# A change to a kernel

A Trainium2 kernel in Tile. Each change is traced through the code before it is run; then its result is given, and at the end why.

## The inputs

From the reference program:

~~~python
D_MODEL = 1024
BATCH = 1
SEQ = 512
DEPTH = 2
CHUNK = 64
Q_BLOCK = 128
PLE_DIM = 256
MLA_HEADS = 4
MLA_NOPE = 64
MLA_ROPE = 32
MLA_V = 64
MLA_Q_RANK = 192
MLA_KV_RANK = 128
ROPE_THETA = 10000.0
DIFF_HEADS = 4
DIFF_QK = 64
DIFF_V = 2 * DIFF_QK
SB_HEADS = 4
SB_D = 64
REL_BUCKETS = 32
REL_MAX_DIST = 128
N_EXPERTS = 16
N_GROUPS = 4
EXPERTS_PER_GROUP = N_EXPERTS // N_GROUPS
TOP_K = 2
D_EXPERT = 512
MLA_IN = MLA_Q_RANK + MLA_KV_RANK + MLA_ROPE
DIFF_IN = 2 * DIFF_HEADS * 2 * DIFF_QK + DIFF_HEADS * DIFF_V
SB_IN = 3 * SB_HEADS * SB_D
D_IN = MLA_IN + DIFF_IN + SB_IN
D_MIX = MLA_HEADS * MLA_V + DIFF_HEADS * DIFF_V + SB_HEADS * SB_D
DEEPNORM_ALPHA = (2 * DEPTH) ** 0.25
DEEPNORM_BETA = (8 * DEPTH) ** -0.25
EPS = 1e-5
NEG_INF = -1e30
kernel_name = "hybrid_chunk_causal_mla_diff_stickbreak_moe"
~~~

The reference program's inputs, by name, type and shape:

~~~text
x: float32 [1, 512, 1024]
p: float32 [2, 1, 512, 256]
positions: int32 [1, 512]
w_in: float32 [2, 1024, 2656]
mla_q_norm: float32 [2, 192]
mla_w_uq: float32 [2, 192, 384]
mla_kv_norm: float32 [2, 128]
mla_w_ukv: float32 [2, 128, 512]
diff_lambda_q1: float32 [2, 64]
diff_lambda_k1: float32 [2, 64]
diff_lambda_q2: float32 [2, 64]
diff_lambda_k2: float32 [2, 64]
diff_subln: float32 [2, 128]
rel_bias: float32 [32, 4]
w_o: float32 [2, 1024, 1024]
ln1_g: float32 [2, 1024]
ln1_b: float32 [2, 1024]
router_w: float32 [1024, 16]
router_b: float32 [16]
w_gate: float32 [2, 16, 1024, 512]
w_up: float32 [2, 16, 1024, 512]
w_down: float32 [2, 16, 512, 1024]
ple_proj: float32 [2, 256, 1024]
ple_gate: float32 [2, 1024, 1024]
ln2_g: float32 [2, 1024]
ln2_b: float32 [2, 1024]
~~~

## The kernel

This version passes the check below. Parts that the changes do not touch are left out, as marked.

~~~python
import math
from contextlib import ExitStack
from fractions import Fraction
import concourse.bass as bass
import concourse.tile as tile
from concourse import mybir
from concourse._compat import with_exitstack
F32 = mybir.dt.float32
F32R = mybir.dt.float32r
BF = mybir.dt.bfloat16
I32 = mybir.dt.int32
U32 = mybir.dt.uint32
AF = mybir.ActivationFunctionType
OP = mybir.AluOpType
AX = mybir.AxisListType
NEG = -1e30
EPS = 1e-5
L, S, D, NT = 2, 512, 1024, 4
NE, DE = 16, 512
ALPHA = (2 * L) ** 0.25
LINE = 640
CAP = 112
B_AT = (1152, 512, 768, 0)
STEPS = [(None, 15), (-90, 14), (-63, 13), (-45, 12), (-31, 11), (-22, 10), (-15, 9), (-11, 8), (-7, 7), (-6, 6),
         (-5, 5), (-4, 4), (-3, 3), (-2, 2), (-1, 1), (0, 0), (1, 17), (2, 18), (3, 19), (4, 20), (5, 21), (6, 22),
         (7, 23), (8, 24), (12, 25), (16, 26), (23, 27), (32, 28), (46, 29), (64, 30), (91, 31)]
C_ID, C_IOTA = 0, 128
C_COL = 256
# ... lines 29 to 31 left out
C_KEEP = C_T8 + 8
C_STRICT, C_CHUNK, C_TRI = C_KEEP, C_KEEP + 128, C_KEEP + 192
C_ALL = C_TRI + 128
# ... lines 35 to 55 left out
TWO_PI = 2 * Fraction("3.14159265358979323846264338327950288419716939937510582")
def parts(x):
    out = []
    for bits in (9, 21, 48):
        v = Fraction(round(x * 2 ** bits), 2 ** bits)
        out.append(float(v))
        x -= v
    return out
def residue(w):
    x = Fraction(2) ** w
    return x - round(x / TWO_PI) * TWO_PI
@with_exitstack
def tile_kernel(ctx, tc, A, out):
    nc = tc.nc
    V, SC, PE, G = nc.vector, nc.scalar, nc.tensor, nc.gpsimd
    f32 = lambda ap: ap.bitcast(F32)
    one = ctx.enter_context(tc.tile_pool(name="one", bufs=1))
    w2 = ctx.enter_context(tc.tile_pool(name="w2", bufs=5))
    w4 = ctx.enter_context(tc.tile_pool(name="w4", bufs=4))
    sm = ctx.enter_context(tc.tile_pool(name="sm", bufs=4))
    ps = ctx.enter_context(tc.tile_pool(name="ps", bufs=2, space=bass.MemoryType.PSUM))
    dr = ctx.enter_context(tc.tile_pool(name="dr", bufs=1, space=bass.MemoryType.DRAM))
    FLEX = (10, 13)
    MRING = [(4, 6), (14, 15), (5, 7)]
    TEMP = 11
    LAST = 8
    TPOS = 3
    SLOTS = [i for i in range(15) if i not in (*FLEX, TEMP, LAST)]
    RA = one.tile([128, len(SLOTS), 2048], F32R, name="RA")
    NRAW = 3
    RAW = one.tile([128, NRAW, 2048], F32, name="RAW")
    VB = one.tile([128, 4096], F32, name="VB")
    CT = one.tile([128, C_KEEP], F32, name="CT")
    IDB = one.tile([128, 128], BF, name="IDB")
    STB = one.tile([128, 128], BF, name="STB")
    CHB = one.tile([128, 64], BF, name="CHB")
    IOB = one.tile([128, 128], BF, name="IOB")
    TRB = one.tile([128, 128], BF, name="TRB")
    ONB = one.tile([128, 128], BF, name="ONB")
    ONF = one.tile([128, 128], F32, name="ONF")
    MLA_FIRST = (3, 2)
    MLA_REST = "a1 a0 n3 n2 n1 t3 l3 n0 t2 l2 t1 l1 t0 l0"
    FETCHED = (("u", 0, 0), ("u", 0, 1), ("d", 0, 0))
    LAST_RING = [(14, 12), (5, 7), (0, 2), (1, 3), (4, 6)]
    ON_POOL = (0,)
    HALF = one.tile([128, 8], F32, name="HALF")
    lnp = ctx.enter_context(tc.tile_pool(name="lnp", bufs=1))
    RW = one.tile([128, 8, 32], F32R, name="RW")
    RB = one.tile([128, 16], F32, name="RB")
    ID = CT[:, C_ID:C_ID + 128]
    col = lambda k: CT[:, k:k + 1]
    bias_d = dr.tile([4, 128, 1280], F32, name="bias_d")
    row_d = dr.tile([4, LINE], F32, name="row_d")
    line_d = dr.tile([4, 128, LINE], F32, name="line_d")
    tab_d = dr.tile([3, 16, 512], F32, name="tab_d")
    h1_d = [dr.tile([S, D], F32, name=f"h1_{i}") for i in range(L)]
    h2_d = [dr.tile([S, D], F32, name=f"h2_{i}") for i in range(L)]
    ov_d = [dr.tile([2, 4, NE, 128], I32, name=f"ov_{i}") for i in range(L)]
    y_d = [dr.tile([S, D], F32, name=f"y_{i}") for i in range(L)]
    def acc(tag="mm"):
        return ps.tile([128, 512], F32, tag=tag, name=tag)
    def trp():
        return ps.tile([128, 4, 128], F32, tag="tr", name="trp")
    def after(later, earlier, wait=mybir.DependencyClass.NoSync):
        for e in earlier:
            tc.add_manual_dep(later.ins, e.ins.name, mybir.DependencyInfo(wait, mybir.DependencyReason.DATA),
                              reason="order")
    def hint(label):
        E = mybir.EngineType
        tc.mark_branch_hint_location(label, "LikelyTaken", engines=[E.PE, E.DVE, E.Activation, E.Pool, E.SP])
    def R(slot, off, n, k=None):
        ap = (RA[:, SLOTS.index(slot)] if slot in SLOTS else state[f"slot{slot}"])[:, off:off + n]
        return ap.rearrange("p (k n) -> p k n", k=k) if k else ap
    def bc(src, n):
        return bass.AP(tensor=src.tensor, offset=src.offset, ap=[[0, 128], [1, n]])
    def column(src, n):
        return bass.AP(tensor=src.tensor, offset=src.offset, ap=[[1, n], [1, 1]])
    k1024 = lambda t: t.rearrange("p (k c) -> p k c", c=1024)
    k512 = lambda t: t.rearrange("p (k c) -> p k c", c=512)
    k256 = lambda t: t.rearrange("p (k c) -> p k c", c=256)
    tsl = lambda t: slice(t * 128, (t + 1) * 128)
    def take(name, dtype, tag="LN"):
        state[name] = lnp.tile([128, 2048], dtype, name=name, tag=tag)
    state = {"ring": [0, 1, 2], "hold": [], "first": [], "copies": [], "log": []}
    take("LN", F32)
    def raw_chunk(pieces, n):
        i = state["ring"].pop(0)
        state["ring"].append(i)
        t = (RAW[:, i] if i < NRAW else state[f"raw{i}"])[:, :n]
        for view, src in pieces:
            d = nc.sync.dma_start(view(t), src)
            state["last_load"] = d
            if state["hold"]:
                after(d, state["hold"], mybir.DependencyClass.Sync)
        return t
    def split(src, hi, lo, scale=None):
        if scale is None:
            return [SC.copy(hi, src), V.tensor_sub(lo, src, f32(hi))]
        return [SC.activation(hi, src, AF.Copy, scale=scale),
                V.scalar_tensor_tensor(lo, src, scale, f32(hi), op0=OP.mult, op1=OP.subtract)]
    def convert(raw, pair, n):
        hi, lo = R(pair[0], 0, n), R(pair[1], 0, n)
        for a in range(0, n, 1024):
            b = min(n, a + 1024)
            cast = SC.copy(hi[:, a:b], raw[:, a:b])
            after(cast, state["copies"])
            state["subs"] = [V.tensor_sub(lo[:, a:b], raw[:, a:b], f32(hi[:, a:b]))]
            after(state["subs"][0], state["first"])
            state["log"].append((cast, state["subs"][0]))
        return hi, lo
    def chunk512(src, pair):
        hi, lo = convert(raw_chunk([(k512, src)], 2048), pair, 2048)
        return k512(hi), k512(lo)
    def mm3(o, sh, sl, mh, ml, start, stop):
        PE.matmul(o, sh, mh, start=start, stop=False)
        PE.matmul(o, sh, ml, start=False, stop=False)
        return PE.matmul(o, sl, mh, start=False, stop=stop)
    HS = (0, 1, 2, 3)
    def hT(part, k):
        return R(HS[2 * part + k // 4], (k % 4) * 512, 512)
    def rows_to_T(row, t, tags=("tr", "tr"), behind=()):
        subs, his = [], []
        for g in range(2):
            p = acc(tags[g]).rearrange("p (j n) -> p j n", j=4)
            for j in range(4):
                after(PE.transpose(p[:, j], row[:, tsl(4 * g + j)], ID), behind)
            hi, lo = [R(HS[2 * i + g], 0, 2048, 4)[:, :, tsl(t)] for i in range(2)]
            done = split(p, hi, lo)
            subs.append(done[1])
            his.append(done[0])
        return subs, his
    def base(t, a=0, b=1024):
        return VB[:, t * 1024 + a:t * 1024 + b]
    VD = VB[:, :2048].rearrange("p (t n) -> p t n", t=4)
    VS = VB[:, 2048:3072].rearrange("p (t n) -> p t n", t=4)
    VM = RAW[:, 2, 1024:].rearrange("p (t n) -> p t n", t=4)
    SC.dma_start(CT, A["consts"][:, :C_KEEP])
    masks = w4.tile([128, C_ALL - C_KEEP], F32, name="masks", tag="w4")
# ... lines 194 to 214 left out
    W_IN = [A["w_in"][l].rearrange("(k p) c -> p k c", p=128) for l in range(L)]
    def first_chunks(l):
        raw = first_raw if l == 0 else raw_chunk([(k256, W_IN[l][:, :, 2400:2656])], 2048)
        hi, lo = convert(raw, (5, 7), 2048)
        return k256(hi), k256(lo)
    def value_chunks(l):
        return [chunk512(W_IN[l][:, 4 * i:4 * i + 4, 1376:1888], ((4, 6), (5, 7))[i]) for i in range(2)]
    def layer_params(l):
        q = G if l == 0 else nc.sync
        gq = sm.tile([128, 4], F32, name="gq", bufs=1)
# ... lines 225 to 230 left out
        lv = w2.tile([128, 4, 64], F32, name="lv", tag="w2")
# ... lines 232 to 234 left out
        le = sm.tile([128, 2], F32, name="le", bufs=1)
# ... lines 236 to 238 left out
    MAGIC = 1.5 * 2.0 ** 23
    def nearest(o, x, unit):
        V.tensor_scalar(o, x, MAGIC * unit, None, op0=OP.add)
        V.tensor_scalar(o, o, -MAGIC * unit, None, op0=OP.add)
    def axpy(o, x, s, y):
        V.scalar_tensor_tensor(o, x, s, y, op0=OP.mult, op1=OP.add)
    def rotary_tables():
        p64 = w2.tile([128, 64], I32, name="p64", tag="w2")
        G.dma_start(p64, bass.AP(tensor=pos.tensor, offset=pos.offset, ap=[[0, 16], [64, 8], [1, 64]]))
        ag = w4.tile([128, 10, 64], F32, name="ag", tag="w4")
        ang, t0, d1, d2, r0, hh, mm_, ll, kk = (ag[:, i] for i in range(9))
        V.tensor_copy(ang, p64)
        V.tensor_scalar(ang, ang, col(K_INV), None, op0=OP.mult)
# ... lines 252 to 264 left out
        V.tensor_scalar(ll, d1, c1[2], None, op0=OP.mult)
# ... lines 266 to 275 left out
        halfpi = sm.tile([128, 1], F32, name="halfpi", bufs=1)
# ... lines 277 to 280 left out
        SC.activation(cos_t, cos_t, AF.Sin, scale=-1.0, bias=halfpi)
# ... lines 282 to 284 left out
    def router_weights():
        rwr = w2.tile([128, 8, 16], F32, name="rwr", tag="w2")
        G.dma_start(rwr, A["router_w"].rearrange("(k p) e -> p k e", p=128))
        split(rwr, RW[:, :, :16], RW[:, :, 16:])
        G.dma_start(RB, bc(A["router_b"], 16))
    def bias_lines():
        relb = sm.tile([32, 4], F32, name="relb", bufs=1)
        G.dma_start(relb, A["rel_bias"])
        oneh = w4.tile([32, LINE], F32, name="oneh", tag="w4")
        G.dma_start(oneh, A["onehot"])
        ln = w4.tile([4, LINE], F32, name="ln", tag="w4")
# ... lines 296 to 303 left out
    def position_flag():
        prow = w2.tile([1, 512], I32, name="prow", tag="w2")
        G.dma_start(prow, bass.AP(tensor=pos.tensor, offset=pos.offset, ap=[[512, 1], [1, 512]]))
        it = w2.tile([1, 512], I32, name="it", tag="w2")
        G.iota(it, pattern=[[-1, 512]], base=0, channel_multiplier=0)
        after(V.tensor_tensor(it, it, prow, op=OP.add), state["first"])
        V.tensor_tensor(it, it, prow[:, 0:1].to_broadcast([1, 512]), op=OP.bitwise_xor)
        df = w2.tile([1, 512], F32, name="df", tag="w2")
        V.tensor_scalar(df, it, 0.0, None, op0=OP.not_equal)
        mxd = sm.tile([1, 1], F32, name="mxd", bufs=1)
        V.tensor_reduce(mxd, df, axis=AX.X, op=OP.max)
        flag = sm.tile([1, 1], I32, name="flag", bufs=1)
        V.tensor_copy(flag, mxd)
        return flag
    def relative_bias(flag):
# ... lines 319 to 324 left out
        with tc.If(odd > 0):
            kf = state["LN"][:, :1024].rearrange("p (a n) -> p a n", a=2)
            rel = state["LN"][:, 1024:].rearrange("p (a n) -> p a n", a=2)
            made = w4.tile([128, 2, 512], F32, name="made", tag="w4")
            sums = [w4.tile([128, 2, 512], F32, name="sums4", tag="w4") for _ in range(2)]
# ... lines 330 to 361 left out
    for l in range(L):
# ... lines 363 to 367 left out
        def project_vd():
            vd = value_chunks(l)
            for t in range(NT):
                p = acc()
                for k in range(8):
                    w = vd[k // 4]
                    mm3(p, hT(0, k)[:, tsl(t)], hT(1, k)[:, tsl(t)], w[0][:, k % 4], w[1][:, k % 4], k == 0, k == 7)
                SC.copy(VD[:, t], p)
# ... lines 376 to 399 left out
        ring = [(4, 6), (5, 7)]
        def turn(ring=ring):
            ring.append(ring.pop(0))
            return ring[-1]
        def in_chunk(ranges, pair=None):
            n = sum(b - a for a, b in ranges)
            pieces, o = [], 0
            for a, b in ranges:
                pieces.append((lambda t, o=o, m=b - a: t.rearrange("p (k c) -> p k c", k=8)[:, :, o:o + m],
                               W_IN[l][:, :, a:b]))
                o += b - a
            hi, lo = convert(raw_chunk(pieces, 8 * n), pair or turn(), 8 * n)
            return (hi.rearrange("p (k c) -> p k c", k=8), lo.rearrange("p (k c) -> p k c", k=8))
        def proj_T(w, c0):
            p = acc()
            for k in range(8):
                mm3(p, w[0][:, k, c0:c0 + 128], w[1][:, k, c0:c0 + 128], hT(0, k), hT(1, k), k == 0, k == 7)
            return p
# ... lines 418 to 431 left out
        def scores_packed(head, qb):
            q, k, kl = head[:3]
            s = acc("s")
            n = max(256, 128 * (qb + 1))
            PE.matmul(s[:, :n], q[:, tsl(qb)], k[:, :n], start=True, stop=False)
            PE.matmul(s[:, :n], q[:, tsl(qb)], kl[:, :n], start=False, stop=False)
            return s
        def scores(qh, ql, kh, kl, qb, rows):
            s = acc("s")
            n = max(256, 128 * (qb + 1))
            mm3(s[:, :n], qh[:rows, tsl(qb)], ql[:rows, tsl(qb)], kh[:rows, :n], kl[:rows, :n], True, False)
            return s
        def to_PT(P, n, eng):
            p = trp()
            for kb in range(n // 128):
                PE.transpose(p[:, kb], P[:, tsl(kb)], ID)
            pt = w2.tile([128, 512], F32, name="pt", tag="w2")
            src = p.rearrange("p a b -> p (a b)")[:, :n]
            (SC.copy if eng is SC else V.tensor_copy)(pt[:, :n], src)
            return pt
        MIX = [[R(s, o + 512 * i, 512) for i in range(2)]
               for s, o in ((14, 0), (14, 1024), (11, 0), (11, 1024), (9, 0), (9, 1024), (8, 0), (8, 1024))]
        sig, exps = [], []
        def attend_sb(j, heads):
            av = acc("av")
            for qb in range(4):
                n = 128 * (qb + 1)
                pts = []
                for o in range(2):
                    s = scores_packed(heads[o], qb)
                    PE.matmul(s[:, n - 128:n], IDB, STB, start=False, stop=True)
                    E = w4.tile([128, 2, 512], F32, name="E", tag="w4")
                    sig.append(SC.activation(E[:, 1, :n], s[:, :n], AF.Sigmoid, scale=-1.0))
                    sig.append(SC.activation(E[:, 0, :n], s[:, :n], AF.Sigmoid))
                    pr = w2.tile([128, 512], F32, name="pr", tag="w2")
# ... lines 467 to 475 left out
        nlam = sm.tile([128, 1], F32, name="nlam", bufs=1)
        def attend_diff(h, heads, pending=None):
            op_ = acc("av").rearrange("p (a b) -> p a b", a=4)
            rz4 = sm.tile([128, 4], F32, name="rz4")
            ss = sm.tile([128, 4], F32, name="ss")
            bias = []
            if h % 2 == 0:
                LN = state["LN"]
                nc.sync.dma_start(LN[:, :1280], bias_d[h])
                bias = [LN[:, B_AT[qb]:B_AT[qb] + 128 * qb + 128] for qb in range(4)]
            else:
                bt = w2.tile([128, 512], F32, name="bt", tag="w2")
                LN = state["LN"]
# ... lines 489 to 491 left out
            for qb in range(4):
# ... lines 493 to 495 left out
                E = w4.tile([128, 2, 512], F32, name="E", tag="w4")
                mx = sm.tile([128, 2], F32, name="mx2")
                z = sm.tile([128, 2], F32, name="z2")
                for m in range(2):
# ... lines 500 to 503 left out
                    nb = sm.tile([128, 1], F32, name="nb2")
                    V.tensor_scalar(nb, mx[:, m:m + 1], -1.0, None, op0=OP.mult)
                    exps.append(SC.activation(E[:, m, :n], E[:, m, :n], AF.Exp, bias=nb, accum_out=z[:, m:m + 1]))
                rz2 = sm.tile([128, 1], F32, name="rz2")
                V.reciprocal(rz2, z[:, 1:2])
                V.reciprocal(rz4[:, qb:qb + 1], z[:, 0:1])
                c = sm.tile([128, 1], F32, name="c")
# ... lines 511 to 515 left out
            on = w2.tile([128, 4, 128], F32, name="on", tag="w2")
            for qb in range(4):
                SC.activation(on[:, qb], op_[:, qb], AF.Square, scale=rz4[:, qb:qb + 1], accum_out=ss[:, qb:qb + 1])
            vs_ = sm.tile([128, 4], F32, name="vs")
            V.tensor_scalar(vs_, ss, 1.0 / 128, EPS, op0=OP.mult, op1=OP.add)
            fs = sm.tile([128, 4], F32, name="fs")
# ... lines 522 to 525 left out
            def finish():
                p = trp()
                for qb in range(4):
                    PE.transpose(p[:, qb], on[:, qb], ID)
                split(p.rearrange("p a b -> p (a b)"), MIX[2 + h][0], MIX[2 + h][1], gq[:, 3:4])
            return finish
        MQK = [[R(h, 512 * i, 512) for i in range(4)] for h in range(4)]
# ... lines 533 to 535 left out
        SWAP = [(i + 16) % 32 for i in range(32)]
        rsq = sm.tile([128, 2, 4], F32, name="rsq", bufs=1)
        m2 = lambda ap: ap.rearrange("p h n -> p (h n)")
        def project_mla():
# ... lines 540 to 543 left out
            sq = w4.tile([128, 2, 512], F32, name="sq", tag="w4")
# ... lines 545 to 549 left out
            ROPE = RAW[:, 2, :1024].rearrange("p (a n) -> p a n", a=2)
# ... lines 551 to 554 left out
            kr = w4.tile([128, 2, 512], F32, name="kr", tag="w4")
# ... lines 556 to 562 left out
            ckg = w2.tile([128, 512], F32, name="ckg", tag="w2")
            SC.activation(ckg, pb, AF.Copy, scale=gq[:, 2:3])
            sqk = w2.tile([128, 512], F32, name="sqk", tag="w2")
            SC.activation(sqk, pb, AF.Square)
            return ROPE, (sq, sqk, ckg)
        def latent_norm(sq, sqk, ckg):
# ... lines 569 to 574 left out
            nv = sm.tile([128, 8], F32, name="nv", bufs=1)
            V.tensor_scalar(nv[:, :4], stp[:, :4], 1.0 / 192, EPS, op0=OP.mult, op1=OP.add)
            V.tensor_scalar(nv[:, 4:], stp[:, 4:8], 1.0 / 128, EPS, op0=OP.mult, op1=OP.add)
            nr = sm.tile([128, 8], F32, name="nr", bufs=1)
# ... lines 579 to 581 left out
            dg = w2.tile([128, 4, 128], F32, name="dg", tag="w2")
# ... lines 583 to 588 left out
        def up_mla(ROPE):
# ... lines 590 to 592 left out
            UN, UR, UKV = [], [], []
# ... lines 594 to 634 left out
        def attend_mla(qb):
            n = 128 * (qb + 1)
            av = acc("av").rearrange("p (j n) -> p j n", j=4)
            for j in range(2):
                pts = []
                for o in range(2):
# ... lines 641 to 643 left out
                    mx = sm.tile([128, 1], F32, name="mx")
                    V.tensor_reduce(mx, s[:, :n], axis=AX.X, op=OP.max)
                    nb = sm.tile([128, 1], F32, name="nb")
                    V.tensor_tensor(nb, mx, rsq[:, 1, qb:qb + 1], op=OP.mult)
                    P = w2.tile([128, 512], F32, name="P", tag="w2")
                    z = sm.tile([128, 1], F32, name="z")
                    exps.append(SC.activation(P[:, :n], s[:, :n], AF.Exp, bias=nb, scale=rsq[:, 0, qb:qb + 1],
                                              accum_out=z))
                    rz = sm.tile([128, 1], F32, name="rz")
# ... lines 653 to 661 left out
        SBQ = lambda j, *a: proj_qk(1888 + 128 * j, 2144 + 128 * j, *a)
        DQ = lambda h, *a: proj_qk(352 + 128 * h, 864 + 128 * h, *a)
        def relative():
            if l > 0:
                return
            relative_bias(flag)
        def zero_sums():
            if l > 0:
                return
            zero = w4.tile([128, 1024], F32, name="zero", tag="w4")
            G.memset(zero, 0.0)
            for i in range(L):
                for t in range(NT):
                    nc.sync.dma_start(y_d[i][tsl(t), :], zero)
# ... lines 676 to 705 left out
        def w_o_chunk(ks, half, pair):
            pieces = [(lambda v, i=i: k512(v)[:, i:i + 2], w_o[:, ks[i]:ks[i] + 2, half * 512:(half + 1) * 512])
                      for i in (0, 2)]
            hi, lo = convert(raw_chunk(pieces, 2048), pair, 2048)
            return {k: (k512(hi)[:, i], k512(lo)[:, i]) for i, k in enumerate(ks)}
        def project_o(WO, half, t, ks, scale, total=None):
            p = acc()
            for k in ks:
                mm3(p, MIX[k][0][:, tsl(t)], MIX[k][1][:, tsl(t)], WO[k][0], WO[k][1], k == ks[0], k == ks[-1])
            b = base(t, 512 * half, 512 * half + 512)
            if total is None:
                V.scalar_tensor_tensor(b, b, scale, p, op0=OP.mult, op1=OP.add)
            else:
                V.tensor_tensor_reduce(b, p, b, scale=scale, scalar=0.0, op0=OP.add, op1=OP.add, accum_out=total)
        EARLY, LATE = (6, 7, 2, 3), (4, 5, 0, 1)
        ORDER = "2mrE3u"
        wop, WO = [], []
        todo = [(half, t) for half in range(2) for t in (3, 2, 0, 1)]
        def next_weights():
            WO.append(w_o_chunk(EARLY, len(WO), wop[len(WO)]))
        for c in ORDER:
            if c == "m":
                ROPE, stats = project_mla()
                wop.append(ring[-1])
                finish()
            elif c == "r":
                ups = up_mla(ROPE)
                latent_norm(*stats)
                wop.append(ring[-1])
            elif c == "u":
                up_rest(*ups)
            elif c == "E":
# ... lines 738 to 740 left out
                for i in range(2):
                    half, t = todo.pop(0)
                    project_o(WO[half], half, t, EARLY, ALPHA)
            else:
                finish = attend_diff(int(c), dq[int(c)], finish if c == "2" else None)
        nc.sync.dma_start(state["LN"][:, :1024], bc(A["ln1_g"][l], 1024))
        nc.sync.dma_start(state["LN"][:, 1024:], bc(A["ln1_b"][l], 1024))
# ... lines 748 to 755 left out
        for half, t in todo:
            project_o(WO[half], half, t, EARLY, ALPHA)
        WO = [w_o_chunk(LATE, half, ((4, 6), (10, 13))[half]) for half in range(2)]
        mring = MRING[:]
        prow_ = w4.tile([128, 4, 256], F32, name="prow_", tag="w4")
        nc.sync.dma_start(prow_, A["p"][l, 0].rearrange("(t p) d -> p t d", p=128))
        pT = [[R(12, 512 * (2 * i + kd), 512) for kd in range(2)] for i in range(2)]
        for kd in range(2):
            p = trp()
            for t in range(NT):
                PE.transpose(p[:, t], prow_[:, t, tsl(kd)], ID)
            split(p.rearrange("p a b -> p (a b)"), pT[0][kd], pT[1][kd], 0.5)
        wg = A["ple_gate"][l].rearrange("(k p) c -> p k c", p=128)
        wp = A["ple_proj"][l].rearrange("(k p) c -> p k c", p=128)
        def proj_weights(q, pj=None):
            pr_ = w2.tile([128, 512], F32, name="pr_", tag="w2")
            nc.sync.dma_start(k256(pr_), wp[:, :, q * 256:(q + 1) * 256])
            if pj is None:
                pj = w4.tile([128, 2, 512], F32R, name="pj", tag="w4")
            split(pr_, pj[:, 0], pj[:, 1])
            return [k256(pj[:, i]) for i in range(2)]
        def gate_weights(q, pair):
            src = wg[:, :, q * 256:(q + 1) * 256]
            return [k256(x) for x in convert(raw_chunk([(k256, src)], 2048), pair, 2048)]
        scaled = set()
        def scale_columns(q):
            scaled.add(q)
            for t in range(NT):
                b = base(t, 256 * q, 256 * q + 256)
                SC.activation(b, b, AF.Copy, scale=ALPHA)
        def embed(q, t, g0, pj):
            p = acc("s" if q or t < 2 else "mm")
            for k in range(8):
                mm3(p[:, :256], hT(0, k)[:, tsl(t)], hT(1, k)[:, tsl(t)], g0[0][:, k], g0[1][:, k], k == 0, k == 7)
            for kd in range(2):
                mm3(p[:, 256:], pT[0][kd][:, tsl(t)], pT[1][kd][:, tsl(t)], pj[0][:, kd], pj[1][:, kd],
                    kd == 0, kd == 1)
            th = w2.tile([128, 512], F32, name="th", tag="w2")
            SC.activation(th[:, :256], p[:, :256], AF.Tanh, scale=0.5)
            prod = V.scalar_tensor_tensor(th[:, :256], th[:, :256], 1.0, p[:, 256:], op0=OP.add, op1=OP.mult)
            if q == 0 and t >= 2:
                after(prod, [ohs_made])
            b = base(t, 256 * q, 256 * q + 256)
            if q in scaled:
                return lambda: V.tensor_tensor(b, b, th[:, :256], op=OP.add)
            V.scalar_tensor_tensor(b, b, ALPHA, th[:, :256], op0=OP.mult, op1=OP.add)
        pows, squares = {}, {}
        LN = state["LN"]
        def first_norm(t):
            row = base(t)
            sums = sm.tile([128, 3], F32, name="sums")
            for half in range(2):
                project_o(WO[half], half, t, LATE, 1.0, sums[:, half:half + 1])
            nm = sm.tile([128, 1], F32, name="nm")
            V.tensor_scalar(nm, sums[:, 0:1], sums[:, 1:2], -1.0 / 1024, op0=OP.add, op1=OP.mult)
            sq = RAW[:, 2, :1024]
            squares[t] = SC.activation(sq, row, AF.Square, bias=nm, accum_out=sums[:, 2:3])
            z = w4.tile([128, 1024], F32, name="z", tag="w4")
            V.scalar_tensor_tensor(z, row, nm, LN[:, :1024], op0=OP.add, op1=OP.mult)
            ve = sm.tile([128, 1], F32, name="ve")
            V.tensor_scalar(ve, sums[:, 2:3], 1.0 / 1024, EPS, op0=OP.mult, op1=OP.add)
            rs = sm.tile([128, 1], F32, name="rs")
            pows[t] = G.tensor_tensor(rs, ve, HALF[:, 0:1], op=OP.pow)
            for i in range(2):
                c = slice(512 * i, 512 * i + 512)
                V.scalar_tensor_tensor(row[:, c], z[:, c], rs, LN[:, 1024 + c.start:1024 + c.stop],
                                       op0=OP.mult, op1=OP.add)
            nc.sync.dma_start(h1_d[l][tsl(t), :], row)
        def logits(t):
            for k in range(8):
                PE.matmul(plg[:, t, :32], hT(0, k)[:, tsl(t)], RW[:, k], start=k == 0, stop=False)
                PE.matmul(plg[:, t, :16], hT(1, k)[:, tsl(t)], RW[:, k, :16], start=False, stop=k == 7)
# ... lines 828 to 840 left out
        for e in exps:
            after(e, [lam])
        state["ring"] = [0, 1, 2]
        ew0 = gate_weights(0, (5, 7)), proj_weights(0)
        T4 = lambda n, dt=F32: sm.tile([128, 4, 16], dt, name=n, bufs=1)
        T8 = lambda n, dt=F32: sm.tile([128, 2, 4, 16], dt, name=n, bufs=1)
        sco = T4("sco")
        lgs = sm.tile([128, 4, 32], F32, name="lgs", bufs=1)
        SC.copy(lgs, plg[:, :, :32])
        V.tensor_add(sco, lgs[:, :, :16], lgs[:, :, 16:])
        SC.activation(sco, sco, AF.Exp, scale=-1.0)
        V.tensor_scalar(sco, sco, 1.0, None, op0=OP.add)
        V.reciprocal(sco, sco)
        sel = T4("sel")
        V.tensor_tensor(sel, sco, RB[:, None, :].to_broadcast([128, 4, 16]), op=OP.add)
        g4 = lambda ap: ap.rearrange("p t (g e) -> p (t g) e", g=4)
        pr = w2.tile([128, 16, 6], F32, name="pr6", tag="w2")
        e4 = g4(sel)
# ... lines 859 to 861 left out
        grs = sm.tile([128, 4, 4], F32, name="grs", bufs=1)
        V.tensor_reduce(grs.rearrange("p t g -> p (t g)"), pr, axis=AX.X, op=OP.max)
        fm = sm.tile([128, 4], F32, name="fm")
        V.tensor_reduce(fm, grs, axis=AX.X, op=OP.max)
        key = sm.tile([128, 4, 4], F32, name="key", bufs=2)
        V.tensor_tensor(key, grs, fm[:, :, None].to_broadcast([128, 4, 4]), op=OP.is_equal)
        V.tensor_tensor(key, key, CT[:, None, C_W4:C_W4 + 4].to_broadcast([128, 4, 4]), op=OP.mult)
        fm = sm.tile([128, 4], F32, name="fm")
        V.tensor_reduce(fm, key, axis=AX.X, op=OP.max)
# ... lines 871 to 876 left out
        top = sm.tile([128, 4, 8], F32, name="top", bufs=1)
        tix = sm.tile([128, 4, 8], U32, name="tix", bufs=1)
        for t in range(NT):
            V.max(top[:, t], msk[:, t])
        for t in range(NT):
            V.max_index(tix[:, t], top[:, t], msk[:, t])
        tif = sm.tile([128, 2, 4], F32, name="tif", bufs=1)
        V.tensor_copy(tif, tix[:, :, :2].rearrange("p t c -> p c t"))
        oh = T8("oh")
        c8 = lambda ap: ap.rearrange("p c t e -> p (c t) e")
        V.tensor_tensor(c8(oh), CT[:, None, C_IOTA:C_IOTA + 16].to_broadcast([128, 8, 16]),
                        tif.rearrange("p c t -> p (c t)")[:, :, None].to_broadcast([128, 8, 16]), op=OP.is_equal)
        mb = T4("mb", BF)
        V.tensor_tensor(mb, oh[:, 0], oh[:, 1], op=OP.add)
        prk = acc("av")
        rkv = prk[:, :64].rearrange("p (t e) -> p t e", t=4)
        for t in range(NT):
            PE.matmul(rkv[:, t], TRB, mb[:, t], start=True, stop=t == 0)
            for u in range(t):
                PE.matmul(rkv[:, t], ONB, mb[:, u], start=False, stop=u == t - 1)
        for t in range(NT):
            PE.matmul(prk[:, 64:80], ONB, mb[:, t], start=t == 0, stop=t == 3)
        B = sm.tile([128, 2, 4, 80], BF, name="B", bufs=1)
# ... lines 900 to 902 left out
        rank = sm.tile([128, 8], F32, name="rank", bufs=1)
        tmp = T8("tmp")
        V.tensor_tensor(tmp, oh, rkv[:, None].to_broadcast([128, 2, 4, 16]), op=OP.mult)
        V.tensor_reduce(rank, c8(tmp), axis=AX.X, op=OP.add)
        def slot_tables(j, name):
            pv = acc("av")
            ohs = w2.tile([128, 8, 128], BF, name="ohs", tag="w2")
            for i in range(8):
                made = V.tensor_scalar(ohs[:, i], IOB, float(CAP + 128 * (j - 1) if j else 0), rank[:, i:i + 1],
                                       op0=OP.add, op1=OP.is_equal)
                for m in range(2):
                    PE.matmul(pv[:, :16], ohs[:, i], c8(B)[:, i, 16 * m:16 * m + 16], start=i + m == 0, stop=i + m == 8)
            ti = sm.tile([128, 16], I32, name=f"ti{name}", bufs=1)
            V.tensor_scalar(ti, pv[:, :16], 1024.0, None, op0=OP.add)
            return ti, made, pv, ohs
        def slot_gates(pv, ohs, name):
            for i in range(8):
                PE.matmul(pv[:, 32:80], ohs[:, i], c8(B)[:, i, 32:], start=i == 0, stop=i == 7)
            vv = sm.tile([128, 48], F32, name="vv", bufs=1)
            SC.copy(vv, pv[:, 32:80])
            gs = sm.tile([128, 16], F32, name=f"gs{name}", bufs=1)
            V.tensor_add(gs, vv[:, :16], vv[:, 16:32])
            V.tensor_add(gs, gs, vv[:, 32:])
            return gs
        def gate_parts(made):
            after(V.tensor_tensor(tmp, oh, sco[:, None].to_broadcast([128, 2, 4, 16]), op=OP.mult), [made])
            gate = sm.tile([128, 2, 4], F32, name="gate", bufs=1)
            g8 = gate.rearrange("p c t -> p (c t)")
            V.tensor_reduce(g8, c8(tmp), axis=AX.X, op=OP.add)
            den = sm.tile([128, 4], F32, name="den", bufs=1)
# ... lines 933 to 935 left out
            for i in range(3):
                gb = sm.tile([128, 8], BF, name="gb", bufs=2)
# ... lines 938 to 944 left out
        cmx = sm.tile([128, 1], F32, name="cmx", bufs=1)
        V.tensor_reduce(cmx, prk[:, 64:80], axis=AX.X, op=OP.max)
        cmi = sm.tile([128, 1], I32, name="cmi", bufs=1)
        V.tensor_copy(cmi, cmx)
        def gather(dst, idx):
            G.indirect_dma_start(out=dst, out_offset=None, in_=h1_d[l],
                                 in_offset=bass.IndirectOffsetOnAxis(ap=idx.bitcast(U32), axis=0),
                                 bounds_check=S - 1, oob_is_err=False)
        def scatter(src, idx, dst):
            G.indirect_dma_start(out=dst, out_offset=bass.IndirectOffsetOnAxis(ap=idx.bitcast(U32), axis=0),
                                 in_=src, in_offset=None, bounds_check=S - 1, oob_is_err=False, compute_op=OP.add)
# ... lines 956 to 958 left out
        def pair_columns(k):
            return slice(256 * (k // 2) + k % 2, 256 * (k // 2 + 1), 2)
        def fetch_tokens(e):
            if e == 0:
                xg = raw_chunk([], 1024)[:CAP]
            else:
                xg = w4.tile([128, 1024], F32, name="xg", tag="w4")[:CAP]
            G.memset(xg, 0.0)
            gather(xg, ti[:CAP, e:e + 1])
            return xg
        def turn_tokens(e, xg):
            xh, xl = [R(8 + e % 2, o, 8 * CAP, 8) for o in (0, 1024)]
            for g in range(2):
                p = trp()
                for jj in range(4):
                    PE.transpose(p[:, jj, :CAP], xg[:, pair_columns(4 * g + jj)], ID[:CAP, :CAP])
                split(p[:, :, :CAP], xh[:, 4 * g:4 * g + 4], xl[:, 4 * g:4 * g + 4])
            return xh, xl
        fetched = {}
        def fetch_chunk(w, e, i):
            src = {"g": wgt, "u": wup, "d": wdn}[w][e]
            return raw_chunk([(k1024, src[:, 2 * i:2 * i + 2])], 2048)
        def expert_chunk(w, e, i):
            if (w, e, i) == ("g", 0, 0):
                state["first"], state["copies"] = [pows[0]], [squares[0]]
            elif (w, e, i) == ("g", 0, 1):
                state["first"], state["copies"] = [pows[0]], [his[-1]]
            elif (w, e, i) == ("u", 0, 1):
                state["first"] = [ohs_made]
            raw = fetched.pop((w, e, i), None)
            hi, lo = convert(fetch_chunk(w, e, i) if raw is None else raw, turn(mring), 2048)
            if e == 0:
                state["first"], state["copies"] = [], []
            return k512(hi), k512(lo)
        def first_matmul(w, e, xs, between=None, chunks=None):
            p = acc(("mm", "av")[e % 2])[:CAP]
            for i in range(2):
                hi, lo = chunks[i] if chunks else expert_chunk(w, e, i)
                for kk_ in range(4):
                    k = 4 * i + kk_
                    made = mm3(p, xs[0][:, k], xs[1][:, k], hi[:, kk_], lo[:, kk_], k == 0, k == 7)
                    if between and k == BETWEEN:
                        between([made])
            return p
        def overflow():
            most = nc.values_load(cmi[0:1, 0:1], min_val=0, max_val=S)
            with tc.If(most > CAP, label=f"over{l}"):
                for j in range(1, 5):
                    to, _, *slots_ = slot_tables(j, "o")
                    go = slot_gates(*slots_, "o")
                    nc.sync.dma_start(ov_d[l][0, j - 1].rearrange("e s -> s e"), to)
                    nc.sync.dma_start(ov_d[l][1, j - 1].rearrange("e s -> s e"), go.bitcast(I32))
                i = state["ring"][0]
                W = (RAW[:, i] if i < NRAW else state[f"raw{i}"]).rearrange("p (k c) -> p k c", k=4)
                W2 = W.rearrange("p k c -> p (k c)").rearrange("p (k c) -> p k c", k=2)
                with tc.For_i(0, NE, 1) as e:
                    for j in range(4):
                        idx = []
                        for i in range(2):
                            ix = sm.tile([128, 1], I32, name=f"ix{i}")
                            nc.sync.dma_start(ix, ov_d[l][i, j, bass.ds(e, 1), :].rearrange("e s -> s e"))
                            idx.append(ix)
                        xg = w4.tile([128, 1024], F32, name="xg", tag="w4")
                        G.memset(xg, 0.0)
                        gather(xg, idx[0])
                        xt = w4.tile([128, 8, 128], F32, name="xt", tag="w4")
                        for g in range(2):
                            p = trp()
                            for jj in range(4):
                                PE.transpose(p[:, jj], xg[:, pair_columns(4 * g + jj)], ID)
                            SC.copy(xt[:, 4 * g:4 * g + 4], p)
                        pgu = []
                        for w in (wgt, wup):
                            p = acc("s")
                            for i in range(2):
                                nc.sync.dma_start(
                                    W2, w[bass.ds(e, 1), :, 2 * i:2 * i + 2].rearrange("e p j c -> (e p) j c"))
                                for k in range(4):
                                    PE.matmul(p, xt[:, 4 * i + k], W[:, k], start=i + k == 0, stop=i + k == 4)
                            pgu.append(p)
                        sg = w2.tile([128, 512], F32, name="sg", tag="w2")
                        SC.activation(sg, pgu[0], AF.Silu)
                        V.tensor_tensor(sg, sg, pgu[1], op=OP.mult)
                        p = trp()
                        for kd in range(4):
                            PE.transpose(p[:, kd], sg[:, tsl(kd)], ID)
                        ht = w2.tile([128, 4, 128], F32, name="ht", tag="w2")
                        SC.copy(ht, p)
                        yt = w4.tile([128, 1024], F32, name="yt", tag="w4")
                        py = [acc("s") for _ in range(2)]
                        for i in range(2):
                            nc.sync.dma_start(W2, wdn[bass.ds(e, 1), :, 2 * i:2 * i + 2].rearrange("e p k c -> (e p) k c"))
                            for half in range(2):
                                for k in range(2):
                                    PE.matmul(py[half], ht[:, 2 * i + k], W2[:, k, half * 512:half * 512 + 512],
                                              start=i + k == 0, stop=i + k == 2)
                        for half in range(2):
                            V.tensor_scalar(yt[:, half * 512:half * 512 + 512], py[half], idx[1].bitcast(F32), None,
                                            op0=OP.mult)
                        scatter(yt, idx[0], y_d[l])
        take("slot15", F32R)
        for i, slot in enumerate(FLEX):
            take(f"raw{NRAW + i}", F32, str(slot))
            state["ring"].append(NRAW + i)
        take(f"raw{NRAW + len(FLEX)}", F32, str(TEMP))
        state["ring"].insert(TPOS, NRAW + len(FLEX))
        BETWEEN = 3
        more = l + 1 < L
        EMBEDS = {2: 1, 6: 2} if more else {2: 1, 6: 2, 10: 3}
        chunks = [expert_chunk("g", 0, i) for i in range(2)]
        xg = fetch_tokens(0)
        for c in FETCHED:
            fetched[c] = fetch_chunk(*c)
        for t in range(NT):
            embed(0, t, *ew0)
        gs = slot_gates(*slots, "")
        overflow()
        xs = turn_tokens(0, xg)
        pg = first_matmul("g", 0, xs, chunks=chunks)
        for e in range(NE):
            sg = w2.tile([128, 512], F32, name="sg", tag="w2")[:CAP]
            SC.activation(sg, pg, AF.Silu)
            xn = turn_tokens(e + 1, fetch_tokens(e + 1)) if e + 1 < NE else None
            pu = first_matmul("u", e, xs)
            V.tensor_tensor(sg, sg, pu, op=OP.mult)
            turned = []
            def turn_hidden(earlier):
                for i in range(2):
                    x = w2.tile([128, 512], F32R, name=f"ht{i}", tag="w2")[:, :4 * CAP]
                    turned.append(x.rearrange("p (k n) -> p k n", k=4))
                p = trp()
                for kd in range(4):
                    after(PE.transpose(p[:, kd, :CAP], sg[:, tsl(kd)], ID[:CAP, :CAP]), earlier)
                return split(p[:, :, :CAP], *turned)
            def ln2_weights():
                take("LN", F32)
                for i, nme in enumerate(("ln2_g", "ln2_b")):
                    d = nc.sync.dma_start(state["LN"][:, 1024 * i:1024 * i + 1024], bc(A[nme][l], 1024))
                    after(d, [state["last_load"]])
            def down(ps_):
                for i in range(2):
                    hi, lo = [x.rearrange("p k c -> p (k c)").rearrange("p (k c) -> p k c", k=2)
                              for x in expert_chunk("d", e, i)]
                    for half, p in enumerate(ps_):
                        c = slice(512 * half, 512 * half + 512)
                        for k in range(2):
                            mm3(p, turned[0][:, 2 * i + k], turned[1][:, 2 * i + k], hi[:, k, c], lo[:, k, c],
                                i + k == 0, i + k == 2)
            def weigh(p, half):
                SC.activation(yt[:, half * 512:(half + 1) * 512], p, AF.Copy, scale=gs[:CAP, e:e + 1])
            if e + 1 == NE:
                take("last", F32R, str(LAST))
                pick = state["slot11"][:, :512] if more else w2.tile([128, 512], F32R, name="pick", tag="w2")
                yh, yl = state["last"][:CAP, :1024], state["last"][:CAP, 1024:]
                for t in range(NT):
                    V.tensor_scalar(pick[:, tsl(t)], CT[:, C_IOTA:C_IOTA + 128], float(128 * t), tok,
                                    op0=OP.add, op1=OP.is_equal)
                if more:
                    ew3 = (gate_weights(3, turn(mring)),
                           proj_weights(3, state["slot11"][:, 512:1536].rearrange("p (a n) -> p a n", a=2)))
                turn_hidden([])
                py = [acc("mm")[:CAP] for _ in range(2)]
                down(py)
                state["ring"] = [i for i in state["ring"] if i < NRAW]
                ln2_weights()
                rows = []
                for t in range(NT):
                    rows.append(w4.tile([128, 1024], F32, name="row", tag="w4"))
                    nc.sync.dma_start(rows[t], y_d[l][tsl(t), :])
                for t in range(NT):
                    after(V.tensor_tensor(base(t), base(t), rows[t], op=OP.add), state["subs"])
                for half in range(2):
                    c = slice(512 * half, 512 * half + 512)
                    split(py[half], yh[:, c], yl[:, c], gs[:CAP, e:e + 1])
            else:
                if e in EMBEDS:
                    q = EMBEDS[e]
                    weights = gate_weights(q, turn(mring)), proj_weights(q)
                    for t in range(NT):
                        embed(q, t, *weights)
                if e == max(EMBEDS):
                    if more:
                        scale_columns(3)
                    else:
                        mring[:] = LAST_RING
                if more and e + 3 == NE:
                    for i, slot in ((NRAW, FLEX[0]), (NRAW + len(FLEX), TEMP)):
                        state["ring"].remove(i)
                        take(f"slot{slot}", F32R, str(slot))
                    at_ = [15 in pair for pair in mring].index(True)
                    mring[at_] = (14, FLEX[0])
                pg = first_matmul("g", e + 1, xn, turn_hidden)
                xs = xn
                yt = w4.tile([128, 1024], F32, name="yt", tag="w4")[:CAP]
# ... lines 1153 to 1157 left out
            if e == NE - 2:
                if more:
                    params = layer_params(l + 1)
                tok = sm.tile([128, 1], F32, name="tok", bufs=1)
                V.tensor_copy(tok, ti[:, NE - 1:])
        LN = state["LN"]
        chain = {}
        def norm_sums(t):
            row = rows[t]
            sums = sm.tile([128, 3], F32, name="sums")
# ... lines 1168 to 1174 left out
            nm = sm.tile([128, 1], F32, name="nm")
# ... lines 1176 to 1178 left out
        def norm_scale(t, row, sums, nm):
            chain["z", t] = V.scalar_tensor_tensor(row, row, nm, LN[:, :1024], op0=OP.add, op1=OP.mult)
            ve = sm.tile([128, 1], F32, name="ve")
            chain["v", t] = V.tensor_scalar(ve, sums[:, 2:3], 1.0 / 1024, EPS, op0=OP.mult, op1=OP.add)
            rs = sm.tile([128, 1], F32, name="rs")
            chain["p", t] = G.tensor_tensor(rs, ve, HALF[:, 0:1], op=OP.pow)
            return rs
# ... lines 1186 to 1198 left out
        at = {}
# ... lines 1200 to 1229 left out
_INS = ['x', 'p', 'positions', 'w_in', 'mla_q_norm', 'mla_w_uq', 'mla_kv_norm', 'mla_w_ukv',
# ... lines 1231 to 1233 left out
def kernel(**inputs):
# ... lines 1235 to 1241 left out
    for name, a in named.items():
        arrays[f"in_{name}_dram"] = a
        args[name] = nc.dram_tensor(f"in_{name}_dram", a.shape, mybir.dt.from_np(a.dtype), kind="ExternalInput").ap()
    res = nc.dram_tensor("out_0_dram", (1, S, D), F32, kind="ExternalOutput").ap()
# ... lines 1246 to 1250 left out
~~~

## The check

Each version is built for the chip and then run in the instruction-level simulator with its race detector on. The run must end, and the outputs must be finite and agree with the reference within bounds. A version can fail by a data race, a semaphore race, a deadlock, NaN or inf, wrong values, a read of memory that it has not written, or a refusal by the build. The simulator fills memory that was never written with NaN and refuses most reads of bytes that still belong to an earlier tile. Tile gives a tile its slot at its first write; tiles of one tag take their slots in the order in which the code first writes them, while other ready work may be reordered; a deadlock over slots is found when the kernel is built.

## Change 1, to the kernel above

~~~diff
--- before.py
+++ after.py
@@ -79,7 +79,6 @@
     MRING = [(4, 6), (14, 15), (5, 7)]
     TEMP = 11
     LAST = 8
-    TPOS = 3
     SLOTS = [i for i in range(15) if i not in (*FLEX, TEMP, LAST)]
     RA = one.tile([128, len(SLOTS), 2048], F32R, name="RA")
     NRAW = 3
@@ -95,7 +94,7 @@
     ONF = one.tile([128, 128], F32, name="ONF")
     MLA_FIRST = (3, 2)
     MLA_REST = "a1 a0 n3 n2 n1 t3 l3 n0 t2 l2 t1 l1 t0 l0"
-    FETCHED = (("u", 0, 0), ("u", 0, 1), ("d", 0, 0))
+    FETCHED = (("u", 0, 0), ("u", 0, 1), ("d", 0, 0), ("d", 0, 1))
     LAST_RING = [(14, 12), (5, 7), (0, 2), (1, 3), (4, 6)]
     ON_POOL = (0,)
     HALF = one.tile([128, 8], F32, name="HALF")
@@ -842,6 +841,7 @@
             after(e, [lam])
         state["ring"] = [0, 1, 2]
         ew0 = gate_weights(0, (5, 7)), proj_weights(0)
+        ew1 = gate_weights(1, FLEX), proj_weights(1)
         T4 = lambda n, dt=F32: sm.tile([128, 4, 16], dt, name=n, bufs=1)
         T8 = lambda n, dt=F32: sm.tile([128, 2, 4, 16], dt, name=n, bufs=1)
         sco = T4("sco")
@@ -906,7 +906,9 @@
         V.tensor_reduce(rank, c8(tmp), axis=AX.X, op=OP.add)
         def slot_tables(j, name):
             pv = acc("av")
-            ohs = w2.tile([128, 8, 128], BF, name="ohs", tag="w2")
+            ohs = R(9, 0, 512).bitcast(BF).rearrange("p (i n) -> p i n", i=8)
+            if j:
+                ohs = w2.tile([128, 8, 128], BF, name="ohs", tag="w2")
             for i in range(8):
                 made = V.tensor_scalar(ohs[:, i], IOB, float(CAP + 128 * (j - 1) if j else 0), rank[:, i:i + 1],
                                        op0=OP.add, op1=OP.is_equal)
@@ -959,10 +961,7 @@
         def pair_columns(k):
             return slice(256 * (k // 2) + k % 2, 256 * (k // 2 + 1), 2)
         def fetch_tokens(e):
-            if e == 0:
-                xg = raw_chunk([], 1024)[:CAP]
-            else:
-                xg = w4.tile([128, 1024], F32, name="xg", tag="w4")[:CAP]
+            xg = w4.tile([128, 1024], F32, name="xg", tag="w4")[:CAP]
             G.memset(xg, 0.0)
             gather(xg, ti[:CAP, e:e + 1])
             return xg
@@ -1057,20 +1056,22 @@
                                             op0=OP.mult)
                         scatter(yt, idx[0], y_d[l])
         take("slot15", F32R)
-        for i, slot in enumerate(FLEX):
-            take(f"raw{NRAW + i}", F32, str(slot))
-            state["ring"].append(NRAW + i)
         take(f"raw{NRAW + len(FLEX)}", F32, str(TEMP))
-        state["ring"].insert(TPOS, NRAW + len(FLEX))
+        state["ring"].append(NRAW + len(FLEX))
         BETWEEN = 3
         more = l + 1 < L
-        EMBEDS = {2: 1, 6: 2} if more else {2: 1, 6: 2, 10: 3}
+        EMBEDS = {6: 2} if more else {4: 2, 9: 3}
         chunks = [expert_chunk("g", 0, i) for i in range(2)]
         xg = fetch_tokens(0)
         for c in FETCHED:
             fetched[c] = fetch_chunk(*c)
         for t in range(NT):
             embed(0, t, *ew0)
+        for t in range(NT):
+            embed(1, t, *ew1)
+        for i, slot in enumerate(FLEX):
+            take(f"raw{NRAW + i}", F32, str(slot))
+            state["ring"].insert(i, NRAW + i)
         gs = slot_gates(*slots, "")
         overflow()
         xs = turn_tokens(0, xg)
~~~

### Trace

**Step 1. The hunks in order.**
- `TPOS` is deleted. Its only printed reader, `state["ring"].insert(TPOS, ...)`, goes too.
- `FETCHED` gains `("d", 0, 1)`, one more prefetched raw chunk.
- `ew1 = gate_weights(1, FLEX), proj_weights(1)` is added: one raw buffer, slots 10 and 13, a `w2` tile and a `w4` tile.
- `ohs` for j = 0 moves from `w2` to slot 9 of `RA`, bitcast to bf16.
- `xg` for expert 0 moves from a raw buffer to tag `w4`.
- `raw3` and `raw4` (tags "10", "13") are taken after the new `embed(1, ...)` and go to the front of the ring. `raw5` (tag "11") is appended.
- `EMBEDS` becomes `{6: 2}` or `{4: 2, 9: 3}`.

**Step 2. The raw ring by hand.** `state["ring"] = [0, 1, 2]`. `ew0` takes raw 0 and `ew1` takes raw 1, leaving [2, 0, 1]. Appending 5 gives [2, 0, 1, 5]. `g,0,0` takes 2 and `g,0,1` takes 0. Of the four fetched chunks, `u,0,0` takes 1, `u,0,1` takes 5, `d,0,0` takes 2 and `d,0,1` takes 0. The ring is then [2, 0, 1, 5] rotated by six, that is [1, 5, 2, 0].

**Step 3. Correction check.** After the two g chunks the ring is [1, 5, 2, 0], and four more pops return it to the same order, so step 2 stands. The inserts at 0 and 1 give [3, 4, 1, 5, 2, 0].

Does a load overwrite a waiting chunk? In trip e = 0, `first_matmul("u", 0, xs)` pops raw 1 and raw 5 from `fetched`. `first_matmul("g", 1, ...)` loads raw 3 and raw 4, and the left-out lines after it presumably hold the call to `down`, which pops raw 2 and raw 0. Trip e = 1 starts its u loads on 1 and 5, whose converts came earlier in the code. Even the g,1 loads touch none of {1, 5, 2, 0}, so no prefetched chunk is lost.

**Step 4. Raw buffers reused before the inserts.** Raw 2 also holds `sq = RAW[:, 2, :1024]` in `first_norm`. The load of `g,0,0` is later in the code than every `squares[t]`, and it overlaps the same tile, so it waits. `squares` and `first_norm` need nothing from that load, so no cycle arises. Raw 1 is refilled by `u,0,0` only after the convert of `ew1`; raw 0 by `d,0,1` after the convert of `g,0,1`. Those are tracked accesses of one tile.

**Step 5. Slots 10 and 13.** Who owns them at `ew1`? `WO = [w_o_chunk(LATE, half, ((4, 6), (10, 13))[half]) ...]` wrote them under `state["slot10"]` and `state["slot13"]`, and `first_norm` reads them through `project_o`. The call of `first_norm` lies in left-out lines before `for e in exps`. `ew1` overwrites after those reads. `embed(1, t, *ew1)` reads the weights, and only then does the code call `take("raw3", F32, "10")`. The new tile therefore needs only the release of readers already written. `ew1` was built from the old tile's views, so the old tile is still the one read.

**Step 6. Overflow.** `i = state["ring"][0]` is now 3, formerly 1. `W` is `state["raw3"]`, free of prefetched data. Its first write is the load into `W2` inside `tc.If` and `tc.For_i`, and its next write is the g,1 load outside. If the branch is not taken, g,1 writes all 2048 columns before its convert reads, so no unwritten byte is read. Does the skipped branch also skip the wait for the old slot 10 readers? Those are the matmuls of `embed(1)`, and Tile schedules an `If` as one unit. The printed lines do not show how a slot first taken inside a branch is treated afterwards. This stays an open risk, with no fault shown.

**Step 7. `ohs` in slot 9.** 512 four-byte columns are 2048 bytes, that is 1024 bf16 values, or 8 × 128; the shape fits. Slot 9 held `MIX[4]` and `MIX[5]`, both in `LATE`, last read in `first_norm`, before `slot_tables`. Readers of `ohs` are the table matmuls and `slot_gates(*slots, "")`. The next writer is `turn_tokens(1, ...)`, since `8 + e % 2` is 9 only for odd e; it comes after `slot_gates`. Expert 0 uses slot 8. Overflow calls have j from 1 to 4 and take the `w2` tile instead. The operands are bf16 in SBUF for both matmul sides, which is legal.

**Step 8. Tag `w4`, four buffers.** Live tiles near expert 0 are `pj` of `ew0`, `pj` of `ew1`, then `xg`: three. The embeds release both `pj` without needing `xg`. Across `overflow()` only `xg` stays, since `turn_tokens(0, xg)` follows. Inside, `xg`, `xt` and `yt` use three more. For j = 1 the next `xg` can reuse the slot of the first once its transposes end; slots come from a free pool, so the outer `xg` is not required to move. A strict rotation would block there, but allocation is not a rotation. `w2` is relieved of the long-lived `ohs` and gains a passing `pr_` and the passing `th` tiles of `embed(1, ...)`.

**Step 9. PSUM.** `embed(1, ...)` asks for `acc("s")` since q is nonzero. Two "s" buffers rotate, each released by the product in `embed`. `pv` stays in "av" from `slot_tables` to `slot_gates` while "s" is used, so it is untouched. In `embed`, each half of the bank closes its group before the other half starts.

**Step 10. Embedding coverage.** Layer 0: q = 0 and 1 up front, 2 at e = 6, 3 through `ew3` with `scale_columns(3)` at e = 6. Layer 1: 0 and 1 up front, 2 at e = 4, 3 at e = 9. Each column block is done once. `LAST_RING`, which reuses the `hT` slots 0 to 3 and slot 12, is installed at e = 9 after the embed of q = 3 in the same trip. At e = 13 of layer 0, `remove(3)` and `remove(5)` both find their entries, and `fetched` is empty.

**Step 11. Weighing.** Data order, slots, banks and shapes close. The riskiest new access is the first write of `raw3` inside the overflow branch; what limits it is that it follows the `embed(1)` loop and that g,1 rewrites the whole buffer. Second is `xg` held in `w4` across that branch. The forecast is a pass, with the remaining doubt on these two.

Verdict before the run: it passes the check (chance of passing: 70 in 100).

### Result

The version deadlocked.

~~~text
DeadlockException: Deadlock detected!
Tile slot11_7223 (needed by I-7508, InstTensorScalarPtr from kernel.py::1115) is waiting for a slot of tag '11' of pool 'lnp' (bufs=1); all of that tag's slots are held by raw5_4315.
Tile xg_4833 (needed by I-4644, BassTileConditionalBlock from kernel.py::1004) is waiting for a slot of tag 'w4' of pool 'w4' (bufs=4); only 1 of that tag's slots is held (by xg_4326), but this control-flow block can't start until as many are free as its body uses.
If the tiles on a line above must be live at the same time, raise bufs= for their tag or give some of them another tag.
  line 1247, in kernel: with tile.TileContext(nc) as tc:
~~~

## Trying a fix

The `xg_4833` line says that the conditional block needs more free `w4` slots than it finds, although only `xg_4326` holds one. The pool has `bufs=4`, so three are free. For each of four `j`, the overflow body writes `xg`, `xt` and `yt`: twelve `w4` tiles, so its demand is likely all four. The change moved expert 0's `xg` from a raw buffer to `w4`; its transposes in `turn_tokens(0, xg)` come after `overflow()`, and block and release wait on each other. The `slot11_7223` line likely only follows: `raw5_4315` holds the prefetched `u,0,1`, converted behind the block. One repair is to release `xg` before the block. Turning the tokens first does so and keeps `xg` in `w4`, whereas a raw buffer would upset the new prefetch ring.

~~~diff
--- before.py
+++ after.py
@@ -1074,6 +1074,6 @@
             state["ring"].insert(i, NRAW + i)
         gs = slot_gates(*slots, "")
+        xs = turn_tokens(0, xg)
         overflow()
-        xs = turn_tokens(0, xg)
         pg = first_matmul("g", 0, xs, chunks=chunks)
         for e in range(NE):
~~~

The transposes now read `xg` before the block, and both `pj` tiles end with the embeds, so all four `w4` slots can come free. The `tr` banks are released by `split`, and the block touches neither slot 8 nor the waiting raw buffers 1, 5, 2 and 0. The remaining risk is `raw3`, first written inside the block by the `W2` loads and reused outside it. No printed line shows a fault there, so a pass is likelier. Chance of passing: 80 in 100.

The patched version was refused by the build.

~~~text
DOES NOT COMPILE: [INTERNAL_ERROR] [NCC_INLA001] Unhandled exception with message: === BIR verification failed ===
Reason: Instruction output is consumed by FP32r matmult I-143 but is not rounded to FP32r
Instruction: I-4266
Opcode: TensorScalarPtr
Instruction Source: (TensorScalarPtr: I-4266)Source Kernel "kernel:"File "kernel.py",line 913
Output index: 0
Argument AP:
Access Pattern: [[45056,128],[1,128]]
Offset: 32768
Memory Location: {RA_72}@SB<0,16512>(128x90112)#Internal DebugInfo: <RA_72||[128, 11, 2048]>
~~~

### A second try, on top of the first

The first fault is gone: the deadlock no longer appears, and the build now gets as far as a refusal that it had hidden. The message names `TensorScalarPtr` I-4266 at line 913, the write of `ohs[:, i]`, into `RA_72`. Its offset 32768 counts bf16 elements: slot 9 is index 8 of `SLOTS`, and 8 × 2048 × 2 gives 32768. `RA` is an `F32R` tile read by FP32r matmul I-143, and the verifier demands that its writers round to FP32r, which a bf16 write through `bitcast(BF)` does not. The change's line `ohs = R(9, 0, 512)...` caused this. `ohs` needs memory outside `RA`; the raw buffers are being refilled and tag "LN" passes to `slot15`, so its own `w2` tile fits best. No other printed line writes `RA` as bf16.

~~~diff
--- before.py
+++ after.py
@@ -907,7 +907,5 @@
         def slot_tables(j, name):
             pv = acc("av")
-            ohs = R(9, 0, 512).bitcast(BF).rearrange("p (i n) -> p i n", i=8)
-            if j:
-                ohs = w2.tile([128, 8, 128], BF, name="ohs", tag="w2")
+            ohs = w2.tile([128, 8, 128], BF, name="ohs", tag="w2")
             for i in range(8):
                 made = V.tensor_scalar(ohs[:, i], IOB, float(CAP + 128 * (j - 1) if j else 0), rank[:, i:i + 1],
~~~

No bf16 write reaches `RA`, so the verifier's complaint ends. `ohs` holds one of five `w2` slots until `slot_gates`, leaving four for the short-lived `th` tiles of both embeds, and it is released before the overflow block. The tile size, 2048 bytes, matches the others, so no space is added. The doubt left is `raw3`, first written in the block, and anything the simulator, not yet reached, may show. A pass remains likelier. Chance of passing: 80 in 100.

The patched version passed the check.

The run confirms that the patch cures both faults for the check: `xg` is released before the block, and no bf16 write reaches `RA`. It was not run on a chip. The retained `raw3` risk showed no fault. The patch gives up one part of the change, `ohs` outside `w2`, and the old order of `overflow()` before expert 0's transposes. That the `slot11_7223` line only follows was a guess. The run bears it out, since neither patch touches tag "11" and that wait is gone too.

## Why change 1 failed

A Tile `If` is scheduled as one unit, so the block's slot demand falls due at its start, and a tile written before the block and read after it cannot supply a slot unless its last readers can run before the block. Before the change, `raw_chunk([], 1024)` kept expert 0's tokens out of `w4`.

The deadlock hid a second fault. The build asks that the writers into `RA`, which an FP32r matmul reads, round to FP32r, and it applied this to `ohs` inside `RA`, although the matmuls of `ohs` read it as bf16.

On a chip. The build stops while the instructions are being ordered, so no program exists and nothing reaches a chip.

The trace in hindsight. Step 8 is false. It met the right tile and closed it with "slots come from a free pool, so the outer `xg` is not required to move". It counted live tiles as if the body's instructions took slots one at a time. It noted that "`turn_tokens(0, xg)` follows" without asking whether that call could run first. As the code stood, its `trp()` tiles came after the block's in the first-write order of tag `tr`; the patched version swaps the two lines. The `if e == 0` branch removed by the change was the visible clue.

Step 7 checked the size, readers and writers of `ohs` in slot 9, but its "which is legal" looked only at the matmul operands. It did not ask which dtype the build expects from a writer into `RA`.

Step 11 ranked the `w4` doubt second, behind `raw3`, which neither message names. Its "Data order, slots, banks and shapes close" is false for the slots. Step 3 guessed that unseen lines hold the call to `down`. The ring counts of steps 2 and 3 recount correctly. The patched version still takes `raw3` after `embed(1)`, so the risk of step 6 is there too and did not fail.

To carry over. When a tile that is written before a Tile `If` and read after it moves to a tag that the body also uses, check that the slots left free are as many as the block asks for at its start, and whether the tile's last readers can run before the block. That demand can exceed the count of tiles live for one `j` of the body: here one `j` uses three `w4` tiles, yet three free slots of four were not enough. When a tile of another dtype moves into an `F32R` tile by `bitcast`, check that its writers still satisfy the FP32r rule.
